# A change to a kernel

A Trainium2 kernel in Tile for eight cores. Each change is traced through the code before it is run; then its result is given, and at the end why.

## The inputs

From the reference program:

~~~python
D_MODEL = 1024
BATCH = 1
SEQ = 256
DEPTH = 2
HEAD_DIM = 64
ROPE_THETA = 10000.0
Q_BLOCK = 128
LN_EPS = 1e-5
A_HEADS = 4
A_KV_RANK = 128
A_IDX_HEADS = 4
A_IDX_DIM = 64
A_TOPK_MAX = 256
B_HEADS = 4
B_BLOCK = 256
B_TOPK_BLOCKS = 3
C_HEADS = 8
C_KV_HEADS = 2
C_WINDOW = 128
N_BRANCH = 3
A_W = A_HEADS * HEAD_DIM
B_W = B_HEADS * HEAD_DIM
C_W = C_HEADS * HEAD_DIM
MIX_W = A_W + B_W + C_W
IN_SIZES = (A_W, A_KV_RANK, A_IDX_HEADS * A_IDX_DIM, A_IDX_DIM, A_IDX_HEADS,
            B_W, B_W, B_W,
            C_W, C_KV_HEADS * HEAD_DIM, C_KV_HEADS * HEAD_DIM,
            N_BRANCH * D_MODEL)
N_IN = sum(IN_SIZES)
N_EXPERTS = 16
N_GROUPS = 4
EXPERTS_PER_GROUP = N_EXPERTS // N_GROUPS
TOP_K = 2
D_EXPERT = 512
DN_ALPHA = (2 * DEPTH) ** 0.25
DN_BETA = (8 * DEPTH) ** -0.25
kernel_name = "hybrid_dsa_moba_swa_groupmoe_deepnorm"
_drawn_inputs = setup_float32
def setup_float32(seed: int = 0) -> dict:
    key = jax.random.key(0)
    ks = jax.random.split(key, 20)
    nrm = lambda k, shape, scale: jax.random.normal(k, shape, jnp.float32) * scale
    w_branch = jnp.concatenate([
        nrm(ks[5], (DEPTH, A_W, D_MODEL), A_W ** -0.5),
        nrm(ks[6], (DEPTH, B_W, D_MODEL), B_W ** -0.5),
        nrm(ks[7], (DEPTH, C_W, D_MODEL), C_W ** -0.5)], axis=1)
    return {
        "x": nrm(ks[0], (BATCH, SEQ, D_MODEL), 1.0),
        "w_in": nrm(ks[1], (DEPTH, D_MODEL, N_IN), D_MODEL ** -0.5),
        "a_w_uk": nrm(ks[2], (DEPTH, A_KV_RANK, HEAD_DIM), A_KV_RANK ** -0.5),
        "a_w_uv": nrm(ks[3], (DEPTH, A_KV_RANK, HEAD_DIM), A_KV_RANK ** -0.5),
        "c_sinks": nrm(ks[4], (DEPTH, C_HEADS), 1.0),
        "w_branch": w_branch,
        "w_o": nrm(ks[8], (DEPTH, D_MODEL, D_MODEL), D_MODEL ** -0.5 * DN_BETA),
        "ln1_g": 1.0 + nrm(ks[9], (DEPTH, D_MODEL), 0.01),
        "ln1_b": nrm(ks[10], (DEPTH, D_MODEL), 0.01),
        "router_w": nrm(ks[11], (D_MODEL, N_EXPERTS), D_MODEL ** -0.5),
        "router_b": nrm(ks[12], (N_EXPERTS,), 0.01),
        "moe_w_gate": nrm(ks[13], (DEPTH, N_EXPERTS, D_MODEL, D_EXPERT), D_MODEL ** -0.5),
        "moe_w_up": nrm(ks[14], (DEPTH, N_EXPERTS, D_MODEL, D_EXPERT), D_MODEL ** -0.5),
        "moe_w_down": nrm(ks[15], (DEPTH, N_EXPERTS, D_EXPERT, D_MODEL), D_EXPERT ** -0.5 * DN_BETA),
        "ln2_g": 1.0 + nrm(ks[16], (DEPTH, D_MODEL), 0.01),
        "ln2_b": nrm(ks[17], (DEPTH, D_MODEL), 0.01),
    }
def setup_float32(seed=0):
    import zlib
    import numpy as np
    out = dict(_drawn_inputs(seed))
    spreads = {}
    factors = {'c_sinks': 8.0, 'ln2_g': 2.929, 'ln2_b': 3.213}
    for name, (base, spread) in spreads.items():
        noise = np.random.default_rng([zlib.crc32(name.encode()), seed]).standard_normal(out[name].shape)
        drawn = base * np.exp(spread * noise) if base else spread * noise
        out[name] = __import__('jax').numpy.asarray(drawn.astype(out[name].dtype))
    for name, factor in factors.items():
        out[name] = (out[name] * factor).astype(out[name].dtype)
    return out
def setup_inputs():
    return {k: jnp.asarray(v).astype(jnp.bfloat16) for k, v in setup_float32(0).items()}
~~~

## The kernel

This version passes the check below. Parts that the changes do not touch are left out, as marked.

~~~python
import numpy as np
import ml_dtypes
from concourse import mybir, bass
F32 = mybir.dt.float32
F16 = mybir.dt.float16
I32 = mybir.dt.int32
BF = mybir.dt.bfloat16
ALU = mybir.AluOpType
ACT = mybir.ActivationFunctionType
AX = mybir.AxisListType
ALPHA = 4.0 ** 0.25
EPS = 1e-5
NEG = -1e30
GROUPS = [list(range(8))]
PE_E, ACT_E, DVE_E, POOL_E, SP_E = (getattr(mybir.EngineType, n) for n in ("PE", "Activation", "DVE", "Pool", "SP"))
CAP = 64
SPL = (0, 384, 512)
ALL = ("core_a", "core_b", "hbm")
# ... lines 19 to 25 stand in the diff
    }
def _tables():
    inv = 1.0 / (10000.0 ** (np.arange(0, 64, 2, dtype=np.float32) / np.float32(64)))
    ang = np.arange(256, dtype=np.float32)[:, None] * inv[None, :].astype(np.float32)
    c, s = np.cos(ang).T.astype(np.float32), np.sin(ang).T.astype(np.float32)
    tk = np.concatenate([c, c, s, s], 0)
# ... lines 32 to 50 left out
    return tk, tq, perm, masks.astype(ml_dtypes.bfloat16)
def kernel(tc, ins, outs):
    nc = tc.nc
    V, S, G, T, SP = nc.vector, nc.scalar, nc.gpsimd, nc.tensor, nc.sync
    tk_np, tq_np, perm_np, masks_np = _tables()
    tk_d = nc.inline_tensor(tk_np, name="tk_tab")
# ... lines 57 to 64 stand in the diff
    qb = pid % 2
    hj = pid // 2
    kvh = pid // 4
    from contextlib import ExitStack
    with ExitStack() as es:
        cpool = es.enter_context(tc.sbuf_pool(name="consts", bufs=1))
        xpool = es.enter_context(tc.sbuf_pool(name="recv", bufs=1))
        wpool = es.enter_context(tc.sbuf_pool(name="weights", bufs=1))
        mpool = es.enter_context(tc.sbuf_pool(name="moew", bufs=1))
        ap = es.enter_context(tc.sbuf_pool(name="acts", bufs=1))
        tp = es.enter_context(tc.sbuf_pool(name="tmps", bufs=2))
# ... lines 76 to 78 left out
        def pst(name, shape, dt=F32):
            return ps_s.tile(shape, dt, name=name, tag="s")
        def pmt(name, shape, dt=F32):
            return ps_m.tile(shape, dt, name=name, tag="m")
        onesb = cpool.tile([128, 128], BF, name="onesb")
        V.memset(onesb[:], 1.0 / 1024.0)
        keep = cpool.tile([128, 512], BF, name="keep")
        G.memset(keep[:], 0.0)
        p_w = ps_w.tile([128, 512], F32, name="p_w")
        last = [None]
        def MM(*a, **k):
            last[0] = T.matmul(*a, **k)
            return last[0]
        def TR(*a, **k):
            last[0] = T.transpose(*a, **k)
            return last[0]
        def after(inst, first):
            tc.add_manual_dep(inst.ins, first.ins.name, mybir.DependencyInfo(mybir.DependencyClass.NoSync, mybir.DependencyReason.DATA))
            return inst
        def warm(n):
            for _ in range(n):
                d = T.matmul(p_w[:], lhsT=onesb[:], rhs=keep[:], start=True, stop=True)
                if last[0] is not None:
                    after(d, last[0])
        warm(5)
        pieces = []
        def load(out, in_):
            d = SP.dma_start(out=out, in_=in_)
            if len(pieces) >= 3:
                tc.add_manual_dep(d.ins, pieces[-3].name, mybir.DependencyInfo(mybir.DependencyClass.Sync, mybir.DependencyReason.DATA))
            pieces.append(d.ins)
            return d
# ... lines 111 to 132 left out
        def dup_weights(l, w, first=None):
            cp = V.tensor_copy if first is None else lambda o, i: after(V.tensor_copy(o, i), first)
            w["ikd"] = wpool.tile([128, 8, 2, 64], BF, name="w_ikd")
            w["kd"] = wpool.tile([128, 8, 2, 2, 64], BF, name="w_kd")
            for t in range(2):
                cp(w["ikd"][:, :, t, :], w["idx"][:, :, 256:320])
            for i in range(2):
                for t in range(2):
                    cp(w["kd"][:, :, i, t, :], w["k"][:, :, i, :])
        def load_w_out(l):
            w = {}
            wb = ins["w_branch"][l]
            w["bc"] = wpool.tile([128, 4, 128], BF, name="w_bc")
            load(w["bc"][:], wb[512:1024].rearrange("(j d) n -> d j n", d=128))
            w["bb"] = wpool.tile([64, 4, 128], BF, name="w_bb")
# ... lines 148 to 155 stand in the diff
            for nm, key, n in (("moe_w_gate", "g", 8), ("moe_w_up", "u", 8), ("moe_w_down", "d", 4)):
                for e in range(2):
                    w[key, e] = mpool.tile([128, n, 4096 // n], BF, name=f"w_m{key}{e}")
                src = [ins[nm][l, e].rearrange("(k p) n -> p k n", p=128) for e in range(2)]
                for h in range(4):
                    for e in range(2):
                        load(w[key, e][:, n // 4 * h:n // 4 * (h + 1), :], src[e][:, n // 4 * h:n // 4 * (h + 1), :])
            return w
        rx = []
        for l in range(2):
            r = {
                "oC": xpool.tile([128, 8, 128], F16, name=f"oCg{l}"),
# ... lines 168 to 178 stand in the diff
        def exchange(l, key, src, **pattern):
            dst = rx[l][key]
            sem = cc.sems[names.index((l, key))]
# ... lines 182 to 188 stand in the diff
        SP.dma_start(out=idb[:], in_=idb_d[:, :])
        masks = cpool.tile([128, 2, 256], BF, name="masks")
        S.dma_start(out=masks[:], in_=masks_d[bass.ds(qb, 1)].rearrange("o p m k -> p (o m) k"))
        wins = [ins["w_in"][l].rearrange("(k p) n -> p k n", p=128) for l in range(2)]
        W = {"idx": load_idx(0, wins[0])}
        idh = cpool.tile([128, 128], F16, name="idh")
        SP.dma_start(out=idh[:], in_=idh_d[:, :])
        tq = cpool.tile([128, 2, 128], F32, name="tq")
        SP.dma_start(out=tq[:], in_=tq_d[:, :, bass.ds(qb * 128, 128)])
        perm = cpool.tile([128, 2, 128], F16, name="perm")
        SP.dma_start(out=perm[:], in_=perm_d[:, :, :])
        tk = cpool.tile([128, 256], F32, name="tk")
        SP.dma_start(out=tk[:], in_=tk_d[:, :])
        load_qkv(0, wins[0], W)
        uk = cpool.tile([128, 2, 64], BF, name="uk")
        SP.dma_start(out=uk[:], in_=ins["a_w_uk"][:, :, :].rearrange("l p d -> p l d"))
        uv = cpool.tile([128, 2, 64], BF, name="uv")
        SP.dma_start(out=uv[:], in_=ins["a_w_uv"][:, :, :].rearrange("l p d -> p l d"))
        sink = cpool.tile([128, 2, 2], BF, name="sink")
        SP.dma_start(out=sink[:], in_=ins["c_sinks"][:, bass.ds(hj * 2, 2)].partition_broadcast(128))
        cmask = cpool.tile([128, 2, 2, 258], BF, name="cmask")
        for l in range(2):
            for u in range(2):
                G.tensor_copy(cmask[:, l, u, 0:256], masks[:, 1, :])
                G.tensor_copy(cmask[:, l, u, 256:257], sink[:, l, u:u + 1])
        ukd = cpool.tile([128, 2, 2, 64], BF, name="ukd")
# ... lines 215 to 234 stand in the diff
        for b in range(2):
# ... lines 236 to 262 stand in the diff
                for i in range(2):
                    for hp in range(2):
                        MM(pp[hp][:], lhsT=perm[64 * hp:64 * hp + 64, i, :], rhs=ab[64 * hp:64 * hp + 64, i], start=(i == 0), stop=(i == 1), tile_position=(64 * hp, 0))
                res = []
                for hp in range(2):
                    r = ap.tile([128, 2, 128], F16, name=f"rot_{nm}{hp}")
                    copies[hp](r[:], pp[hp][:])
                    res.append(r)
                return res
            p_iq = [pmt("p_iq", [128, 128]) for pr in range(2)]
            p_ik = pmt("p_ik", [128, 256])
# ... lines 274 to 290 stand in the diff
            iqr = rotate(ab, "iq", (S.copy, V.tensor_copy))
            iw = tp.tile([128, 4], F32, name="iw")
            S.copy(iw[:], p_iw[:])
# ... lines 294 to 300 stand in the diff
            p_d = [pst("p_d", [128, 2, 256]) for i in range(2)]
            for h in range(4):
                MM(p_d[h // 2][:, h % 2, :], lhsT=iqr[h % 2][:, h // 2, :], rhs=ikr[:], start=True, stop=True)
            for h in range(4):
# ... lines 305 to 308 left out
            for h in range(4):
                (G if h % 2 else V).tensor_scalar(dg[:, h, :], idh[:], iw[:, h:h + 1], None, ALU.mult)
            ck(4)
            kst = ap.tile([128, 3, 256], F16, name="kst")
            V.tensor_tensor(kst[:, 0, :], p_ck[:], tk[:], ALU.mult)
            p_sc = pst("p_sc", [128, 256])
# ... lines 315 to 321 stand in the diff
                V.max(m8[:], src[:])
                V.match_replace(work[:], m8[:], src[:], -3e38)
                src = work
            selm = ap.tile([128, 256], BF, name="selm")
# ... lines 326 to 332 stand in the diff
            abq = ap.tile([128, 2, 2, 128], F16, name="ab_q")
# ... lines 334 to 345 stand in the diff
                ks = tp.tile([128, 256], F32, name="ks")
                S.copy(ks[:], p_kk[:, i, :])
                G.tensor_tensor(kst[:, 1 + i, :], ks[:], tk[:], ALU.mult)
# ... lines 349 to 355 stand in the diff
            qr = rotate(abq, "q", (S.copy, S.copy))
            oC = ap.tile([128, 128], F16, name="oC")
            oB = ap.tile([64, 128], F16, name="oB")
            oA = ap.tile([64, 128], F16, name="oA")
# ... lines 360 to 370 left out
            def softmax(u):
                n = 257 if u < 2 else 256
                p_s = U[u]
                nm = tp.tile([128, 1], F32, name="nm", tag="nm", bufs=4)
# ... lines 375 to 386 left out
            def transposed(u):
                pe, du = U[u]
                p_t = pmt("p_t", [128, 2, 128])
# ... lines 390 to 394 left out
            def output(u):
# ... lines 396 to 398 left out
                for b in range(2):
                    MM(p_o[r0:r0 + 64, :], lhsT=vt[:, b, vidx[u], :], rhs=pts[:, b, :], start=(b == 0), stop=(b == 1), tile_position=(0, r0))
                dst = (oC, oC, oB, oA)[u]
                (V.tensor_copy if u == 3 else S.copy)(dst[r0:r0 + 64, :], p_o[r0:r0 + 64, :])
            th = ap.tile([128, 3, 256], F32, name="th", tag="th")
            p_gs = {}
            def gate(br, k0=0, k1=8):
# ... lines 406 to 412 stand in the diff
            mg = [tp.tile([128, 256], F32, name=f"mg{i}", tag=("z", "t1", "ax")[i], bufs=1) for i in range(3)]
            def branch(i, w, og):
                p = pst("p_br", [128, 256])
                for j in range(4):
                    MM(p[:], lhsT=w[:, j, :], rhs=og[:, 2 * j:2 * j + 2, :], start=(j == 0), stop=(j == 3))
# ... lines 418 to 429 left out
            with tc.high_priority(offset=400):
                MM(U[3][:, 0:256], lhsT=idb[:], rhs=selm[:], start=False, stop=True)
                softmax(3)
            gate(0, 0, 2)
            output(0)
            gate(0, 2, 4)
# ... lines 436 to 443 stand in the diff
            output(2)
            oBg = exchange(l, "oB", oB[:], repeat="R p f -> S p R f")
            with tc.high_priority(offset=400):
                output(3)
            oAg = exchange(l, "oA", oA[:], repeat="R p f -> S p R f")
# ... lines 449 to 451 left out
            warm(1)
            branch(1, WO["bb"], oBg)
            warm(2)
            V.tensor_tensor(mg[2][:], mg[2][:], mg[1][:], ALU.add)
            branch(0, WO["ba"], oAg)
# ... lines 457 to 617 stand in the diff
                        for e in range(2):
# ... lines 619 to 625 stand in the diff
                    V.scalar_tensor_tensor(sg[:, c], sg[:, c], 1.0, p_gu["g"][:, c], ALU.add, ALU.mult)
                    V.tensor_tensor(he[:, c], sg[:, c], p_gu["u"][:, c], ALU.mult)
                def flip(h):
                    hts = range(SPL[h] // 128, SPL[h + 1] // 128)
                    p_h = pmt("p_h", [128, len(hts), 128], F16)
# ... lines 631 to 640 left out
                p_yd = [pmt("p_yd", [128, 512]) for n in range(2)]
                def down(n, h):
                    for ht in range(SPL[h] // 128, SPL[h + 1] // 128):
                        for e in range(2):
                            MM(p_yd[n][64 * e:64 * e + 64, :], lhsT=heT[:, ht, 64 * e:64 * e + 64], rhs=WM["d", e][:, ht, 512 * n:512 * n + 512], start=(ht == 0), stop=(ht == 3), tile_position=(0, 64 * e))
# ... lines 646 to 654 stand in the diff
                down(1, 1)
                ysl = ap.tile([128, 1024], F16, name="ysl")
                for n in range(2):
# ... lines 658 to 703 stand in the diff
~~~

## The check

Each version is built for the chip and then run in the instruction-level simulator with its race detector on. The run must end, and the outputs must be finite and agree with the reference within bounds. A version can fail by a data race, a semaphore race, a deadlock, NaN or inf, wrong values, a read of memory that it has not written, or a refusal by the build. The simulator fills memory that was never written with NaN and refuses most reads of bytes that still belong to an earlier tile. Tile gives a tile its slot at its first write; tiles of one tag take their slots in the order in which the code first writes them, while other ready work may be reordered; a deadlock over slots is found when the kernel is built.

## Change 1, to the kernel above

~~~diff
--- before.py
+++ after.py
@@ -19,7 +19,6 @@
 def input_shard_spec():
     return {
         "w_branch": (None, None, ALL),
-        "w_o": (None, ALL, None),
         "moe_w_gate": (None, ALL, None, None),
         "moe_w_up": (None, ALL, None, None),
         "moe_w_down": (None, ALL, None, None),
@@ -57,8 +56,10 @@
     tq_d = nc.inline_tensor(tq_np, name="tq_tab")
     perm_d = nc.inline_tensor(perm_np, name="perm_tab")
     masks_d = nc.inline_tensor(masks_np, name="mask_tab")
-    tri_d = nc.inline_tensor(np.triu(np.ones((128, 128), np.float16)), name="tri_tab")
-    iota_d = nc.inline_tensor(np.tile(np.arange(1, 65, dtype=np.float32), (128, 1)), name="iota_tab")
+    t = np.arange(128) % 32
+    tri_d = nc.inline_tensor((np.arange(32)[:, None] <= t[None, :]).astype(np.float16), name="tri_tab")
+    blk_d = nc.inline_tensor((t[:, None] == t[None, :]).astype(np.float32) / 1024, name="blk_tab")
+    iota_d = nc.inline_tensor(np.tile(np.arange(1, 65, dtype=np.float16), (128, 1)), name="iota_tab")
     idb_d = nc.inline_tensor(np.eye(128, dtype=np.float32).astype(ml_dtypes.bfloat16), name="idb_tab")
     idh_d = nc.inline_tensor(np.eye(128, dtype=np.float16), name="idh_tab")
     pid = nc.partition_id()
@@ -148,8 +149,10 @@
             load(w["bb"][:], wb[256:512].rearrange("(j d) n -> d j n", d=64))
             w["ba"] = wpool.tile([64, 4, 128], BF, name="w_ba")
             load(w["ba"][:], wb[0:256].rearrange("(j d) n -> d j n", d=64))
-            w["o"] = wpool.tile([128, 1024], BF, name="w_o")
-            load(w["o"][:], ins["w_o"][l])
+            w["o"] = wpool.tile([128, 8, 1024], BF, name="w_o")
+            wo = ins["w_o"][l].rearrange("(r p) n -> p r n", p=128)
+            for h in range(4):
+                load(w["o"][:, 2 * h:2 * h + 2, :], wo[:, 2 * h:2 * h + 2, :])
             return w
         def load_w_moe(l):
             w = {}
@@ -168,11 +171,12 @@
                 "oB": xpool.tile([64, 8, 128], F16, name=f"oBg{l}"),
                 "oA": xpool.tile([64, 8, 128], F16, name=f"oAg{l}"),
             }
-            for h in range(2):
-                r["m", h] = xpool.tile([128, 8, 128], F16, name=f"ym{l}{h}")
+            r["m"] = xpool.tile([128, 8, 32], F16, name=f"mr{l}")
+            r["x1"] = xpool.tile([128, 8, 256], F16, name=f"x1r{l}")
+            r["c"] = xpool.tile([128, 8, 16], F16, name=f"cr{l}")
+            for h in range(2):
                 r["y", h] = xpool.tile([128, 8, 128], F16, name=f"yr{l}{h}")
-                r["x1", h] = xpool.tile([128, 4, 256], F16, name=f"x1T{l}{h}")
-                r["x2", h] = xpool.tile([128, 4, 256], F16, name=f"x2T{h}") if l == 0 else xpool.tile([32, 8, 512], BF, name=f"fa{h}")
+                r["x2", h] = xpool.tile([128, 4, 256], F16, name=f"x2T{h}") if l == 0 else xpool.tile([64, 8, 256], BF, name=f"fa{h}")
             rx.append(r)
         names = [(l, k) for l in range(2) for k in rx[l]]
         cc = es.enter_context(tc.collective(replica_groups=GROUPS, shared_outs=[rx[l][k][:] for l, k in names], sems=len(names)))
@@ -182,7 +186,7 @@
             inc = cc.remote_dma_broadcast_einops(dst[:], src, remote_sem=sem, **pattern)
             cc.wait_inc(sem, inc, acquire=[dst[:]])
             return dst
-        xtok = ap.tile([128, 2, 1024], BF, name="xtok")
+        xtok = ap.tile([128, 2, 1024], BF, name="xtok", tag="xtok")
         for b in range(2):
             load(xtok[:, b, :], ins["x"][0, b * 128:(b + 1) * 128, :])
         idb = cpool.tile([128, 128], BF, name="idb")
@@ -215,20 +219,28 @@
         for t in range(2):
             G.tensor_copy(ukd[:, :, t, :], uk[:])
         load_g(0, wins[0], W)
-        lnr = cpool.tile([64, 128], BF, name="lnr")
+        xraw = cpool.tile([128, 256], BF, name="xraw")
+        lnt = cpool.tile([128, 4, 2, 256], BF, name="lnt")
+        for q in range(4):
+            SP.dma_start(out=xraw[32 * q:32 * q + 32, :], in_=ins["x"][0, bass.ds(pid * 32, 32), 256 * q:256 * q + 256])
+        blk = cpool.tile([128, 128], F32, name="blk")
+        SP.dma_start(out=blk[:], in_=blk_d[:, :])
         for i, nm in enumerate(("ln1_g", "ln1_b", "ln2_g", "ln2_b")):
-            SP.dma_start(out=lnr[16 * i:16 * i + 16, :], in_=ins[nm][:, :].rearrange("l (k p) -> (l k) p", p=128))
+            for q in range(4):
+                SP.dma_start(out=lnt[32 * q:32 * q + 32, i], in_=ins[nm][:, 256 * q:256 * q + 256].partition_broadcast(32))
         rw = cpool.tile([128, 8, 16], BF, name="rw")
         SP.dma_start(out=rw[:], in_=ins["router_w"][:, :].rearrange("(k p) e -> p k e", p=128))
         rbh = cpool.tile([128, 16], BF, name="rbh")
         SP.dma_start(out=rbh[:], in_=ins["router_b"][:].partition_broadcast(128))
         rb = cpool.tile([128, 16], F32, name="rb")
-        tri = cpool.tile([128, 128], F16, name="tri")
+        tri = cpool.tile([32, 128], F16, name="tri")
         SP.dma_start(out=tri[:], in_=tri_d[:, :])
-        iota = cpool.tile([128, 64], F32, name="iota")
+        iota = cpool.tile([128, 64], F16, name="iota")
         SP.dma_start(out=iota[:], in_=iota_d[:, :])
-        ones1 = cpool.tile([128, 128], F16, name="ones1")
+        ones1 = cpool.tile([32, 128], F16, name="ones1")
         G.memset(ones1[:], 1.0)
+        i2 = cpool.tile([128, 9, 2], F16, name="i2")
+        G.memset(i2[:], 0.0)
         WO = load_w_out(0)
         WM = load_w_moe(0)
         xT = [ap.tile([128, 4, 256], F16, name=f"xT{h}") for h in range(2)]
@@ -236,27 +248,25 @@
             for h in range(2):
                 pt = pmt("ps_xT", [128, 4, 128], BF)
                 for k in range(4):
-                    TR(pt[:, k, :], xtok[:, b, (4 * h + k) * 128:(4 * h + k + 1) * 128], idb[:])
+                    TR(pt[:, k, :], xtok[:, b, (2 * k + h) * 128:(2 * k + h + 1) * 128], idb[:])
                 (S.copy if h else V.tensor_copy)(xT[h][:, :, b * 128:(b + 1) * 128], pt[:])
         warm(5)
-        xown = ap.tile([128, 8, 32], F32, name="xown")
-        lnp = cpool.tile([128, 4, 2, 8], F32, name="lnp")
-        def ln_params(first):
-            p_ln = pmt("p_ln", [128, 64], BF)
-            after(TR(p_ln[:], lnr[:], idb[0:64, 0:64]), first)
-            S.copy(lnp[:].rearrange("p i l k -> p (i l k)"), p_ln[:])
-            after(V.tensor_scalar(rb[:], rbh[:], 2.0, None, ALU.mult), first)
+        xown = ap.tile([128, 256], F32, name="xown")
+        S.copy(xown[:], xraw[:])
+        V.tensor_scalar(rb[:], rbh[:], 2.0, None, ALU.mult)
         def mixer(l, xT, W, WO):
             qs = bass.ds(qb * 128, 128)
-            xTq = ap.tile([128, 8, 128], F16, name="xTq")
-            for h in range(2):
-                V.tensor_copy(xTq[:, 4 * h:4 * h + 4], xT[h][:, :, qs])
+            xTq = ap.tile([128, 2, 4, 128], F16, name="xTq")
+            for h in range(2):
+                V.tensor_copy(xTq[:, h], xT[h][:, :, qs])
+            EV, OD = (0, 2, 4, 6), (1, 3, 5, 7)
+            KS = EV + OD
             def xk(k):
-                return xT[k // 4][:, k % 4, :]
+                return xT[k % 2][:, k // 2, :]
             def xq(k):
-                return xTq[:, k, :]
+                return xTq[:, k % 2, k // 2, :]
             def xb(b, k):
-                return xT[k // 4][:, k % 4, b * 128:(b + 1) * 128]
+                return xT[k % 2][:, k // 2, b * 128:(b + 1) * 128]
             wi = W["idx"]
             def rotate(ab, nm, copies):
                 pp = [pmt("p_rot", [128, 2, 128]) for hp in range(2)]
@@ -274,17 +284,17 @@
             p_iw = pst("p_iw", [128, 4])
             for h in range(2):
                 for pr in range(2):
-                    for k in range(4 * h, 4 * h + 4):
+                    for k in (EV, OD)[h]:
                         MM(p_iq[pr][:], lhsT=wi[:, k, 128 * pr:128 + 128 * pr], rhs=xq(k), start=(k == 0), stop=(k == 7))
                 if h == 0:
-                    for k in range(4):
+                    for k in EV:
                         MM(p_ik[:], lhsT=W["ikd"][:, k].rearrange("p t d -> p (t d)"), rhs=xk(k), start=(k == 0), stop=False)
             ab = ap.tile([128, 2, 2, 128], F16, name="ab_iq")
             for pr in range(2):
                 V.tensor_tensor(ab[:, :, pr], p_iq[pr][:].unsqueeze(1).to_broadcast([128, 2, 128]), tq[:], ALU.mult)
-            for k in range(4, 8):
+            for k in OD:
                 MM(p_ik[:], lhsT=W["ikd"][:, k].rearrange("p t d -> p (t d)"), rhs=xk(k), start=False, stop=(k == 7))
-            for k in range(8):
+            for k in KS:
                 MM(p_iw[:], lhsT=xq(k), rhs=wi[:, k, 320:324], start=(k == 0), stop=(k == 7))
             ikr = ap.tile([128, 256], F16, name="ikr")
             V.tensor_tensor(ikr[:], p_ik[:], tk[:], ALU.mult)
@@ -294,7 +304,7 @@
             dg = ap.tile([128, 4, 128], F16, name="dg")
             p_ck = pmt("p_ck", [128, 256])
             def ck(k0):
-                for k in range(k0, k0 + 4):
+                for k in KS[k0:k0 + 4]:
                     MM(p_ck[:], lhsT=W["kd"][:, k, 0].rearrange("p t d -> p (t d)"), rhs=xk(k), start=(k == 0), stop=(k == 7))
             ck(0)
             rl = ap.tile([128, 4, 256], F16, name="rl", tag="rl")
@@ -315,7 +325,7 @@
             MM(p_sc[:], lhsT=idb[:], rhs=masks[:, 0, :], start=True, stop=False)
             for i, h in enumerate((0, 1, 2, 3)):
                 MM(p_sc[:], lhsT=dg[:, h, :], rhs=rl[:, h, :], start=False, stop=(i == 3))
-            work = ap.tile([128, 256], F32, name="work")
+            work = ap.tile([128, 256], F32, name="work", tag="work")
             src = p_sc
             for it in range(8):
                 m8 = tp.tile([128, 8], F32, name="m8")
@@ -326,7 +336,7 @@
             V.tensor_scalar(selm[:], work[:], -2e38, NEG, ALU.is_gt, ALU.mult)
             p_q = pmt("p_q", [128, 2, 128])
             for pr in range(2):
-                for k in range(8):
+                for k in KS:
                     MM(p_q[:, pr, :], lhsT=W["q"][:, k, 2 * pr:2 * pr + 2, :].rearrange("p h d -> p (h d)"), rhs=xq(k), start=(k == 0), stop=(k == 7))
             qf = tp.tile([128, 2, 128], F32, name="qf", bufs=1)
             S.copy(qf[:], p_q[:])
@@ -334,12 +344,12 @@
             for i in range(2):
                 G.tensor_tensor(abq[:, i], qf[:], tq[:, i:i + 1, :].to_broadcast([128, 2, 128]), ALU.mult)
             p_ac = pmt("p_ac", [128, 256])
-            for k in range(8):
+            for k in KS:
                 MM(p_ac[:], lhsT=W["ac"][:, k, :], rhs=xk(k), start=(k == 0), stop=(k == 7))
             ac = ap.tile([128, 256], F16, name="ac")
             S.copy(ac[:], p_ac[:])
             p_kk = pmt("p_kk", [128, 2, 256])
-            for k in range(8):
+            for k in KS:
                 MM(p_kk[:, 0, :], lhsT=W["kd"][:, k, 1].rearrange("p t d -> p (t d)"), rhs=xk(k), start=(k == 0), stop=(k == 7))
             MM(p_kk[:, 1, :], lhsT=ukd[:, l].rearrange("p t d -> p (t d)"), rhs=ac[:], start=True, stop=True)
             for i in range(2):
@@ -349,7 +359,7 @@
             vt = ap.tile([128, 2, 3, 64], F16, name="vt")
             p_v = pmt("p_v", [128, 2, 3, 64])
             for b in range(2):
-                for k in range(8):
+                for k in KS:
                     MM(p_v[:, b, 0:2, :], lhsT=xb(b, k), rhs=W["v"][:, k, :, :], start=(k == 0), stop=(k == 7))
                 MM(p_v[:, b, 2, :], lhsT=ac[:, b * 128:(b + 1) * 128], rhs=uv[:, l, :], start=True, stop=True)
             S.copy(vt[:], p_v[:])
@@ -406,7 +416,7 @@
                 if k0 == 0:
                     p_gs[br] = (pst if br == 0 else pmt)("p_g", [128, 256])
                 p_g = p_gs[br]
-                for k in range(k0, k1):
+                for k in KS[k0:k1]:
                     MM(p_g[:], lhsT=W["g"][:, k, br, :], rhs=xk(k), start=(k == 0), stop=(k == 7))
                 if k1 == 8:
                     S.activation(th[:, br, :], p_g[:], ACT.Tanh, scale=0.5)
@@ -436,8 +446,6 @@
             output(1)
             oCg = exchange(l, "oC", oC[:], repeat="R p f -> S p R f")
             transposed(2)
-            if l == 0:
-                ln_params(last[0])
             with tc.high_priority(offset=400):
                 transposed(3)
             gate(0, 4, 6)
@@ -457,161 +465,135 @@
             mT = ap.tile([128, 256], F16, name="mT")
             V.tensor_tensor(mT[:], mg[2][:], mg[0][:], ALU.add)
             warm(2)
-            ys = spread("ysm", lambda out, ct: MM(out, lhsT=WO["o"][:, ct * 128:(ct + 1) * 128], rhs=mT[:], start=True, stop=True))
-            warm(7)
-            return reduce_tokens(l, "m", ys)
-        def spread(nm, mm):
+            mr = exchange(l, "m", mT[:].rearrange("p (s t) -> p s t", s=8), rearrange="R p s f -> s p R f")
+            p_y = pst("p_y", [128, 256])
+            for r in range(8):
+                for q in range(4):
+                    MM(p_y[32 * q:32 * q + 32, :], lhsT=mr[:, r, :], rhs=WO["o"][:, r, 256 * q:256 * q + 256], start=(r == 0), stop=(r == 7), tile_position=(0, 32 * q))
+            return p_y
+        def spread(nm, ysl, oT):
             ys = []
             for h in range(2):
-                y = ap.tile([128, 8, 4, 32], F16, name=f"{nm}{h}")
+                y = ap.tile([128, 8, 128], F16, name=f"{nm}{h}")
                 for c in range(2):
-                    p_y2 = pmt("p_y2", [128, 2, 256])
-                    for i in range(2):
-                        mm(p_y2[:, i, :], 4 * h + 2 * c + i)
-                    dst = y[:, :, 2 * c:2 * c + 2, :].rearrange("p s c t -> p c s t")
-                    (V.tensor_copy if c else S.copy)(dst, p_y2[:].rearrange("p c (s t) -> p c s t", s=8))
+                    p_y2 = pmt("p_y2", [128, 4, 128])
+                    for s in range(4):
+                        for q in range(4):
+                            a = 256 * q + 128 * h
+                            MM(p_y2[32 * q:32 * q + 32, s, :], lhsT=oT[:, 32 * (4 * c + s):32 * (4 * c + s) + 32], rhs=ysl[:, a:a + 128], start=True, stop=True, tile_position=(0, 32 * q))
+                    (V.tensor_copy if c else S.copy)(y[:, 4 * c:4 * c + 4], p_y2[:])
                 ys.append(y)
             return ys
-        def reduce_tokens(l, key, ys):
-            res = []
-            yr = [exchange(l, (key, h), ys[h][:].rearrange("p s c t -> p s (c t)"), rearrange="R p s f -> s p R f") for h in range(2)]
-            for h in range(2):
-                p_z = pst("p_z", [128, 4, 32])
+        def ln(p_y, xown, gi, l, out, xo, nwarm=16):
+            g, b = lnt[:, gi, l], lnt[:, gi + 1, l]
+            ax = tp.tile([128, 256], F32, name="ax", tag="ax", bufs=1)
+            S.mul(ax[:], xown[:], ALPHA)
+            z = tp.tile([128, 256], F32, name="z", tag="z", bufs=1)
+            zz = tp.tile([128, 256], F32, name="zz", tag="t1", bufs=1)
+            st = tp.tile([128, 2], F32, name="st", bufs=1)
+            p_st = pmt("p_st", [128, 2])
+            V.scalar_tensor_tensor(z[:], p_y, 0.5, ax[:], ALU.mult, ALU.add, accum_out=st[:, 0:1])
+            S.activation(zz[:], z[:], ACT.Square, accum_out=st[:, 1:2])
+            MM(p_st[:], lhsT=blk[:], rhs=st[:], start=True, stop=True)
+            warm(nwarm)
+            ms = tp.tile([128, 2], F32, name="ms", bufs=1)
+            S.copy(ms[:], p_st[:])
+            t1 = tp.tile([128, 256], F32, name="lt", tag="ax", bufs=1)
+            G.tensor_scalar(t1[:], z[:], ms[:, 0:1], None, ALU.subtract)
+            G.tensor_tensor(t1[:], t1[:], g, ALU.mult)
+            w = [tp.tile([128, 1], F32, name=f"lw{i}", bufs=1) for i in range(5)]
+            hi = tp.tile([128, 1], I32, name="rs_h", bufs=1)
+            msq, var, nhv, y, q = (a[:] for a in w)
+            V.scalar_tensor_tensor(msq, ms[:, 0:1], -1.0, ms[:, 0:1], ALU.mult, ALU.mult)
+            V.scalar_tensor_tensor(var, ms[:, 1:2], EPS, msq, ALU.add, ALU.add)
+            V.tensor_scalar(hi[:], var.bitcast(I32), 1, None, ALU.logical_shift_right)
+            V.tensor_scalar(nhv, var, -0.5, None, ALU.mult)
+            V.tensor_scalar(y.bitcast(I32), hi[:], -1, 0x5F3759DF, ALU.mult, ALU.add)
+            for it in range(2):
+                V.tensor_scalar(q, y, y, nhv, ALU.mult, ALU.mult)
+                V.scalar_tensor_tensor(y, q, 1.5, y, ALU.add, ALU.mult)
+            end = V.scalar_tensor_tensor(out, t1[:], y, b, ALU.mult, ALU.add)
+            if xo is not None:
+                V.scalar_tensor_tensor(xo[:], t1[:], y, b, ALU.mult, ALU.add)
+            return end
+        def flipped(x, nm):
+            xs = []
+            for h in range(2):
+                p_t = pmt("p_xt", [128, 128], F16)
+                TR(p_t[:], x[:, 128 * h:128 * h + 128], idh[:])
+                t = ap.tile([128, 4, 32], F16, name=f"xs_{nm}{h}")
+                (V.tensor_copy if h else S.copy)(t[:].rearrange("p q t -> p (q t)"), p_t[:])
+                xs.append(t)
+            return xs
+        def moe(l, x1, WM):
+            own = bass.ds(pid * 2, 2)
+            xt1 = exchange(l, "x1", x1[:], repeat="R p f -> S p R f")
+            xs = flipped(x1, "x1")
+            p_r = pmt("p_r", [128, 16])
+            for h in range(2):
+                for q in range(4):
+                    for i in range(4):
+                        MM(p_r[32 * i:32 * i + 32, :], lhsT=xs[h][:, q, :], rhs=rw[:, 2 * q + h, :], start=(h + q == 0), stop=(h + q == 4), tile_position=(0, 32 * i))
+            warm(5)
+            th = tp.tile([128, 16], F32, name="rth")
+            sel = tp.tile([128, 16], F32, name="sel")
+            mx = tp.tile([128, 4, 2], F32, name="mx")
+            mn = tp.tile([128, 4, 2], F32, name="mn")
+            t1 = tp.tile([128, 4, 4], F32, name="rt")
+            gm = tp.tile([128, 1], F32, name="gm")
+            aff = tp.tile([128, 16], F32, name="aff")
+            ind = tp.tile([128, 4, 4], F32, name="ind")
+            cw = tp.tile([128, 16], F32, name="cw")
+            den = tp.tile([128, 1], F32, name="den")
+            co = tp.tile([128, 16], F16, name="co")
+            S.activation(th[:], p_r[:], ACT.Tanh, scale=0.5)
+            V.tensor_tensor(sel[:], th[:], rb[:], ALU.add)
+            s4 = sel[:].rearrange("p (g e) -> p g e", g=4)
+            V.tensor_tensor(mn[:], s4[:, :, 0:2], s4[:, :, 2:4], ALU.min)
+            V.tensor_tensor(mx[:], s4[:, :, 0:2], s4[:, :, 2:4], ALU.max)
+            V.tensor_scalar(aff[:], th[:], 0.5, 0.5, ALU.mult, ALU.add)
+            V.tensor_tensor(t1[:, 2], mn[:, :, 0], mn[:, :, 1], ALU.max)
+            V.tensor_tensor(t1[:, 1], mx[:, :, 0], mx[:, :, 1], ALU.min)
+            V.tensor_tensor(t1[:, 0], mx[:, :, 0], mx[:, :, 1], ALU.max)
+            V.tensor_tensor(t1[:, 1], t1[:, 1], t1[:, 2], ALU.max)
+            V.tensor_tensor(t1[:, 3], t1[:, 0], t1[:, 1], ALU.add)
+            V.tensor_tensor(ind[:], s4, t1[:, 1].unsqueeze(2).to_broadcast([128, 4, 4]), ALU.is_ge)
+            V.tensor_reduce(gm[:], t1[:, 3], AX.X, ALU.max)
+            V.tensor_tensor(ind[:].rearrange("p g e -> p (g e)"), ind[:].rearrange("p g e -> p (g e)"), aff[:], ALU.mult)
+            V.scalar_tensor_tensor(cw[:].rearrange("p (g e) -> p g e", g=4), t1[:, 3].unsqueeze(2).to_broadcast([128, 4, 4]), gm[:], ind[:], ALU.is_ge, ALU.mult, accum_out=den[:])
+            V.reciprocal(den[:], den[:])
+            V.tensor_scalar(co[:], cw[:], den[:], None, ALU.mult)
+            cr = exchange(l, "c", co[:], repeat="R p f -> S p R f")
+            warm(5)
+            c2 = tp.tile([128, 8, 2], F16, name="c2")
+            pos = tp.tile([128, 8, 2], F16, name="pos")
+            cnt = tp.tile([128, 2], I32, name="cnt")
+            p_pos = pmt("p_pos", [128, 9, 2])
+            V.tensor_scalar(i2[:, 0:8], cr[:, :, own], 0.0, None, ALU.is_gt)
+            V.tensor_copy(c2[:], cr[:, :, own])
+            MM(p_pos[:], lhsT=tri[:], rhs=i2[0:32], start=True, stop=False)
+            for r in range(8):
+                MM(p_pos[:, r + 1:9, :], lhsT=ones1[:], rhs=i2[0:32, r:r + 1, :].to_broadcast([32, 8 - r, 2]), start=False, stop=(r == 7))
+            V.tensor_tensor(pos[:], p_pos[:, 0:8], i2[:, 0:8], ALU.mult)
+            def experts(pos, first):
+                oh = ap.tile([128, 8, 2, 64], F16, name="oh", tag="xtok")
+                p_x = [pmt("p_xs", [128, 2, 128]) for q in range(4)]
+                for q in range(4):
+                    MM(p_x[q][:].rearrange("p h s -> p (h s)"), lhsT=onesb[0:32, :], rhs=keep[0:32, 0:256], start=True, stop=False)
+                for r in range(0, 8, 2):
+                    V.tensor_tensor(oh[:, r:r + 2], iota[:].unsqueeze(1).unsqueeze(1).to_broadcast([128, 2, 2, 64]), pos[:, r:r + 2].unsqueeze(3).to_broadcast([128, 2, 2, 64]), ALU.is_equal)
+                if first:
+                    V.tensor_reduce(cnt[:, 0:1], p_pos[:, 8], AX.X, ALU.max)
                 for r in range(8):
-                    MM(p_z[:], lhsT=idh[:], rhs=yr[h][:, r, :], start=(r == 0), stop=(r == 7))
-                res.append(p_z)
-            return res
-        def ln(p_y, xown, gi, par, nwarm=16):
-            g, b = par[gi], par[gi + 1]
-            ax = tp.tile([128, 8, 32], F32, name="ax", tag="ax", bufs=1)
-            S.mul(ax[:], xown[:], ALPHA)
-            z = tp.tile([128, 8, 32], F32, name="z", tag="z", bufs=1)
-            zb = tp.tile([128, 2, 8, 32], BF, name="zb", bufs=1)
-            p_st = pmt("p_st", [128, 2, 32])
-            for h in range(2):
-                hs = slice(4 * h, 4 * h + 4)
-                V.scalar_tensor_tensor(z[:, hs], p_y[h][:], 0.5, ax[:, hs], ALU.mult, ALU.add)
-                S.activation(zb[:, 1, hs], z[:, hs], ACT.Square)
-                V.tensor_copy(zb[:, 0, hs], z[:, hs])
-            for ct in range(8):
-                MM(p_st[:], lhsT=onesb[:], rhs=zb[:, :, ct, :], start=(ct == 0), stop=(ct == 7))
-            warm(nwarm)
-            msq = tp.tile([128, 32], F32, name="msq", bufs=1)
-            S.activation(msq[:], p_st[:, 0], ACT.Square)
-            mean = tp.tile([128, 32], F32, name="mean", bufs=1)
-            S.copy(mean[:], p_st[:, 0])
-            t1 = tp.tile([128, 8, 32], F32, name="t1", tag="t1", bufs=1)
-            G.tensor_tensor(t1[:], z[:], mean[:].unsqueeze(1).to_broadcast([128, 8, 32]), ALU.subtract)
-            G.tensor_tensor(t1[:], t1[:], g.unsqueeze(2).to_broadcast([128, 8, 32]), ALU.mult)
-            var = tp.tile([128, 32], F32, name="var", bufs=1)
-            V.scalar_tensor_tensor(var[:], p_st[:, 1], EPS, msq[:], ALU.add, ALU.subtract)
-            y = tp.tile([128, 32], F32, name="rs_y", bufs=1)
-            hi = tp.tile([128, 32], I32, name="rs_h", bufs=1)
-            V.tensor_scalar(hi[:], var[:].bitcast(I32), 1, None, ALU.logical_shift_right)
-            V.tensor_scalar(y[:].bitcast(I32), hi[:], -1, 0x5F3759DF, ALU.mult, ALU.add)
-            q = tp.tile([128, 32], F32, name="rs_q", bufs=1)
-            for it in range(2):
-                V.scalar_tensor_tensor(q[:], y[:], -0.5, y[:], ALU.mult, ALU.mult)
-                V.tensor_tensor(q[:], q[:], var[:], ALU.mult)
-                V.scalar_tensor_tensor(y[:], q[:], 1.5, y[:], ALU.add, ALU.mult)
-            return t1, y, b
-        def ln_out(t1, y, b, h, out):
-            hs = slice(4 * h, 4 * h + 4)
-            V.tensor_tensor(t1[:, hs], t1[:, hs], y[:].unsqueeze(1).to_broadcast([128, 4, 32]), ALU.mult)
-            return V.tensor_tensor(out, t1[:, hs], b[:, hs].unsqueeze(2).to_broadcast([128, 4, 32]), ALU.add)
-        def gather_x(l, t1, y, b, nm):
-            xg = []
-            for h in range(2):
-                xs = ap.tile([128, 4, 32], F16, name=f"xs_{nm}{h}")
-                end = ln_out(t1, y, b, h, xs[:])
-                xg.append(exchange(l, (nm, h), xs[:], repeat="R p k t -> S p k (R t)"))
-            if (l, nm) == (0, "x2"):
-                dup_weights(1, W, end)
-            xo = ap.tile([128, 8, 32], F32, name="xo_" + nm)
-            V.tensor_tensor(xo[:], t1[:], b.unsqueeze(2).to_broadcast([128, 8, 32]), ALU.add)
-            return xg, xo
-        def moe(l, x1T, WM):
-            own = bass.ds(pid * 2, 2)
-            grp = bass.ds(hj, 1)
-            p_r = pmt("p_r", [128, 2, 16])
-            for b in range(2):
-                for k in range(8):
-                    MM(p_r[:, b, :], lhsT=x1T[k // 4][:, k % 4, b * 128:(b + 1) * 128], rhs=rw[:, k, :], start=(k == 0), stop=(k == 7))
-            xt1 = ap.tile([128, 2, 1024], F16, name="xt1", tag="xtok")
-            for b in range(2):
-                for h in range(2):
-                    p_x = (pst, pmt)[h]("p_x", [128, 4, 128], F16)
-                    for k in range(4):
-                        TR(p_x[:, k, :], x1T[h][:, k, b * 128:(b + 1) * 128], idh[:])
-                    S.copy(xt1[:, b, 512 * h:512 * h + 512], p_x[:].rearrange("p k t -> p (k t)"))
-            warm(5)
-            th = tp.tile([128, 2, 16], F32, name="rth")
-            sel = tp.tile([128, 2, 16], F32, name="sel")
-            mx = tp.tile([128, 8, 2], F32, name="mx")
-            mn = tp.tile([128, 8, 2], F32, name="mn")
-            t1 = tp.tile([128, 4, 8], F32, name="rt")
-            gm = tp.tile([128, 2], F32, name="gm")
-            geo = tp.tile([128, 2, 2], F32, name="geo")
-            i2 = tp.tile([128, 2, 2], F16, name="i2")
-            pos = tp.tile([128, 2, 2], F32, name="pos")
-            p_pos = pmt("p_pos", [128, 2, 2])
-            def pg(i):
-                return t1[:, i].rearrange("p (b g) -> p b g", b=2)
-            with tc.high_priority(offset=0):
-                S.activation(th[:], p_r[:], ACT.Tanh, scale=0.5)
-                V.tensor_tensor(sel[:], th[:], rb[:].unsqueeze(1).to_broadcast([128, 2, 16]), ALU.add)
-                s8 = sel[:].rearrange("p b (g e) -> p (b g) e", g=4)
-                V.tensor_tensor(mn[:], s8[:, :, 0:2], s8[:, :, 2:4], ALU.min)
-                V.tensor_tensor(mx[:], s8[:, :, 0:2], s8[:, :, 2:4], ALU.max)
-                V.tensor_tensor(t1[:, 2], mn[:, :, 0], mn[:, :, 1], ALU.max)
-                V.tensor_tensor(t1[:, 1], mx[:, :, 0], mx[:, :, 1], ALU.min)
-                V.tensor_tensor(t1[:, 0], mx[:, :, 0], mx[:, :, 1], ALU.max)
-                V.tensor_tensor(t1[:, 1], t1[:, 1], t1[:, 2], ALU.max)
-                V.tensor_tensor(t1[:, 3], t1[:, 0], t1[:, 1], ALU.add)
-                V.tensor_reduce(gm[:], pg(3), AX.X, ALU.max)
-                V.tensor_tensor(geo[:], sel[:, :, own], pg(1)[:, :, grp].to_broadcast([128, 2, 2]), ALU.is_ge)
-                for b in range(2):
-                    V.scalar_tensor_tensor(i2[:, b, :], pg(3)[:, b, grp].to_broadcast([128, 2]), gm[:, b:b + 1], geo[:, b, :], ALU.is_ge, ALU.mult)
-                MM(p_pos[:].rearrange("p b e -> p (b e)"), lhsT=tri[:], rhs=i2[:].rearrange("p b e -> p (b e)"), start=True, stop=False)
-                MM(p_pos[:, 1, :], lhsT=ones1[:], rhs=i2[:, 0, :], start=False, stop=True)
-                V.tensor_tensor(pos[:], p_pos[:], i2[:], ALU.mult)
-            p_n = pmt("p_n", [128, 2])
-            for b in range(2):
-                MM(p_n[:], lhsT=ones1[:], rhs=i2[:, b, :], start=(b == 0), stop=(b == 1))
-            warm(1)
-            c2 = tp.tile([128, 2, 2], F32, name="c2")
-            cnt = tp.tile([128, 2], I32, name="cnt")
-            def weights():
-                aff = tp.tile([128, 2, 16], F32, name="aff")
-                V.tensor_scalar(aff[:], th[:], 0.5, 0.5, ALU.mult, ALU.add)
-                ing = tp.tile([128, 2, 4], F32, name="ing")
-                V.tensor_tensor(ing[:], pg(3), gm[:].unsqueeze(2).to_broadcast([128, 2, 4]), ALU.is_ge)
-                ind = tp.tile([128, 8, 4], F32, name="ind")
-                V.tensor_tensor(ind[:], s8, t1[:, 1].unsqueeze(2).to_broadcast([128, 8, 4]), ALU.is_ge)
-                V.tensor_tensor(ind[:], ind[:], ing[:].rearrange("p b g -> p (b g)").unsqueeze(2).to_broadcast([128, 8, 4]), ALU.mult)
-                cw = tp.tile([128, 2, 16], F32, name="cw")
-                V.tensor_tensor(cw[:], aff[:], ind[:].rearrange("p (b g) e -> p b (g e)", b=2), ALU.mult)
-                den = tp.tile([128, 2], F32, name="den")
-                V.tensor_reduce(den[:], cw[:], AX.X, ALU.add)
-                V.reciprocal(den[:], den[:])
-                V.tensor_tensor(c2[:], cw[:, :, own], den[:].unsqueeze(2).to_broadcast([128, 2, 2]), ALU.mult)
-            def experts(pos, first):
-                oh = ap.tile([128, 4, 64], F16, name="oh")
-                V.tensor_tensor(oh[:], iota[:].unsqueeze(1).to_broadcast([128, 4, 64]), pos[:].rearrange("p b e -> p (b e)").unsqueeze(2).to_broadcast([128, 4, 64]), ALU.is_equal)
-                if first:
-                    V.tensor_reduce(cnt[:, 0:1], p_n[:], AX.X, ALU.max)
-                    weights()
-                ohv = oh[:].rearrange("p (b e) s -> p b (e s)", b=2)
+                    for h in range(2):
+                        for q in range(4):
+                            MM(p_x[q][:, h, :], lhsT=xt1[32 * q:32 * q + 32, r, 128 * h:128 * h + 128], rhs=oh[32 * q:32 * q + 32, r].rearrange("p e s -> p (e s)"), start=False, stop=(r == 7 and h == 1), tile_position=(32 * q, 0))
                 xs = ap.tile([128, 8, 128], F16, name="xsel", tag="rl")
-                for h in range(2):
-                    p_x = pst("p_xs", [128, 4, 128])
-                    for k in range(4):
-                        for b in range(2):
-                            MM(p_x[:, k, :], lhsT=xt1[:, b, (4 * h + k) * 128:(4 * h + k + 1) * 128], rhs=ohv[:, b], start=(b == 0), stop=(b == 1))
-                    (V.tensor_copy if h else S.copy)(xs[:, 4 * h:4 * h + 4], p_x[:])
+                for q in range(4):
+                    (V.tensor_copy if q % 2 else S.copy)(xs[:, 2 * q:2 * q + 2], p_x[q][:])
                 warm(1)
-                ohc = ap.tile([128, 4, 64], F16, name="ohc")
-                G.tensor_tensor(ohc[:], oh[:], c2[:].rearrange("p b e -> p (b e)").unsqueeze(2).to_broadcast([128, 4, 64]), ALU.mult)
+                ohc = ap.tile([32, 8, 2, 64], F16, name="ohc")
+                G.tensor_tensor(ohc[:], oh[0:32], c2[0:32].unsqueeze(3).to_broadcast([32, 8, 2, 64]), ALU.mult)
                 p_gu = {"g": pst("p_g", [128, 512]), "u": pst("p_u", [128, 512])}
                 def gu(key, h):
                     for k in range(8):
@@ -619,7 +601,7 @@
                             MM(p_gu[key][64 * e:64 * e + 64, SPL[h]:SPL[h + 1]], lhsT=xs[:, k, 64 * e:64 * e + 64], rhs=WM[key, e][:, k, SPL[h]:SPL[h + 1]], start=(k == 0), stop=(k == 7), tile_position=(0, 64 * e))
                 sg = ap.tile([128, 512], F32, name="mth", tag="th")
                 he = ap.tile([128, 512], F16, name="he")
-                heT = ap.tile([128, 4, 128], F16, name="heT")
+                heT = ap.tile([128, 4, 128], F16, name="heT", tag="work")
                 def act(h):
                     c = slice(SPL[h], SPL[h + 1])
                     S.activation(sg[:, c], p_gu["g"][:, c], ACT.Tanh, scale=0.5)
@@ -646,9 +628,9 @@
                 down(0, 0)
                 down(1, 0)
                 flip(1)
-                p_ot = pst("p_ot", [128, 2, 128], F16)
-                for b in range(2):
-                    TR(p_ot[:, b, :], ohc[:].rearrange("p (b e) s -> p b (e s)", b=2)[:, b], idh[:])
+                p_ot = pst("p_ot", [128, 8, 32], F16)
+                for r in range(8):
+                    TR(p_ot[:, r, :], ohc[:, r].rearrange("p e s -> p (e s)"), idh[0:32, 0:32])
                 oT = ap.tile([128, 256], F16, name="oT")
                 V.tensor_copy(oT[:], p_ot[:].rearrange("p b t -> p (b t)"))
                 down(0, 1)
@@ -658,46 +640,47 @@
                     (V.tensor_copy if n else S.copy)(ysl[:, 512 * n:512 * n + 512], p_yd[n][:])
                 return ysl, oT
             ysl, oT = experts(pos, True)
-            ys = spread("ysy", lambda out, ct: MM(out, lhsT=ysl[:, ct * 128:(ct + 1) * 128], rhs=oT[:], start=True, stop=True))
+            ys = spread("ysy", ysl, oT)
             longest = nc.values_load(cnt[0:1, 0:1], engines=(PE_E, ACT_E, DVE_E, POOL_E, SP_E), min_val=0, max_val=256)
             with tc.If(longest > CAP):
                 with tc.For_i(0, 256 // CAP - 1, 1) as i:
                     V.tensor_scalar(pos[:], pos[:], float(-CAP), None, ALU.add)
                     ysl2, oT2 = experts(pos, False)
-                    more = spread("ysm", lambda out, ct: MM(out, lhsT=ysl2[:, ct * 128:(ct + 1) * 128], rhs=oT2[:], start=True, stop=True))
+                    more = spread("ysm", ysl2, oT2)
                     for h in range(2):
                         V.tensor_tensor(ys[h][:], ys[h][:], more[h][:], ALU.add)
-            return reduce_tokens(l, "y", ys)
+            yr = [exchange(l, ("y", h), ys[h][:], rearrange="R p s f -> s p R f") for h in range(2)]
+            p_z = pst("p_z", [128, 2, 128])
+            for h in range(2):
+                for r in range(8):
+                    MM(p_z[:, h, :], lhsT=idh[:], rhs=yr[h][:, r, :], start=(r == 0), stop=(r == 7))
+            return p_z[:].rearrange("p h c -> p (h c)")
         for l in range(2):
-            lnv = [lnp[:, i, l, :] for i in range(4)]
             if l == 0:
-                for h in range(2):
-                    xo = V.tensor_copy(xown[:, 4 * h:4 * h + 4], xT[h][:, :, bass.ds(pid * 32, 32)])
-                dup_weights(0, W, xo)
+                dup_weights(0, W)
             with tc.manual_schedule(engines={PE_E}):
                 p_y = mixer(l, xT, W, WO)
-                t1, y, bb = ln(p_y, xown, 0, lnv)
-                x1T, x1own = gather_x(l, t1, y, bb, "x1")
+                x1 = ap.tile([128, 256], F16, name="x1")
+                x1own = ap.tile([128, 256], F32, name="x1own")
+                ln(p_y[:], xown, 0, l, x1[:], x1own)
                 if l == 0:
                     W = {"idx": load_idx(1, wins[1])}
                     load_qkv(1, wins[1], W)
                     load_g(1, wins[1], W)
                     WO = load_w_out(1)
             with tc.manual_schedule(engines={PE_E, DVE_E}):
-                p_z = moe(l, x1T, WM)
+                p_z = moe(l, x1, WM)
                 if l == 0:
                     WM = load_w_moe(1)
-                t1, y, bb = ln(p_z, x1own, 2, lnv, 16 if l == 0 else 11)
+                x2 = ap.tile([128, 256], F16 if l == 0 else BF, name=f"x2{l}")
+                end = ln(p_z, x1own, 2, l, x2[:], xown if l == 0 else None, 16 if l == 0 else 2)
+                if l == 0:
+                    xs = flipped(x2, "x2")
             if l == 0:
-                xT, xown = gather_x(l, t1, y, bb, "x2")
+                xT = [exchange(0, ("x2", h), xs[h][:], repeat="R p k t -> S p k (R t)") for h in range(2)]
+                dup_weights(1, W, end)
             else:
                 for h in range(2):
-                    xf = ap.tile([128, 4, 32], BF, name=f"xf{h}")
-                    ln_out(t1, y, bb, h, xf[:])
-                    p_f = pmt("p_f", [32, 4, 128], BF)
-                    for c in range(4):
-                        TR(p_f[:, c, :], xf[:, c, :], idb[:])
-                    fin = ap.tile([32, 512], BF, name=f"fin{h}")
-                    (V.tensor_copy if h else S.copy)(fin[:], p_f[:].rearrange("t c d -> t (c d)"))
-                    fa = exchange(l, ("x2", h), fin[:], repeat="R p f -> S p R f")
-                    SP.dma_start(out=outs[0][0, :, 512 * h:512 * h + 512].rearrange("(r t) d -> t r d", t=32), in_=fa[:])
+                    fa = exchange(l, ("x2", h), x2[64 * h:64 * h + 64], repeat="R p f -> S p R f")
+                    for q in range(2):
+                        SP.dma_start(out=outs[0][0, :, 512 * h + 256 * q:512 * h + 256 * q + 256].rearrange("(r t) d -> t r d", t=32), in_=fa[32 * q:32 * q + 32])
~~~

### Trace

1. The hunks in order.
- `w_o` leaves the shard spec, so each core holds all of it.
- Tables: `tri` becomes [32,128], `blk` is new, `iota` becomes F16.
- `w["o"]` becomes [128,8,1024].
- Receive buffers: `m` [128,8,32], `x1` [128,8,256], `c` [128,8,16], and a smaller last-layer `x2`.
- `xtok` and `work` get tags that `oh` and `heT` share.
- New constants: `xraw`, `lnt`, `i2`.
- The k order becomes evens then odds, through `EV`, `OD` and `KS`.
- The output projection moves behind an exchange.
- `spread`, `ln`, `moe` and `experts` use a layout of 32 tokens by 4 column quarters on the partitions.
- The ends of both layers use `flipped`, or direct stores.

2. k order. `TR(pt[:, k, :], xtok[..., (2 * k + h) * 128 ...])` puts feature chunk 2k+h in `xT[h][:, k]`. `xk(k)` reads `xT[k % 2][:, k // 2]`: k=0 gives xT[0][:,0], k=5 gives xT[1][:,2], which is chunk 5, and k=7 gives xT[1][:,3]. `KS` begins with 0 and ends with 7, so the flags `k == 0` and `k == 7` still mark the first and last matmul. `gate` and `ck` slice `KS`, so their pieces join without overlap.

3. Second-layer `xT`. `flipped` transposes columns 128h..128h+127 of a [128,256] tile whose partition is 32q+t and whose column means feature 256q+c. The result holds, for each (q,t), feature 256q+128h+c, which is chunk 2q+h. `xs[h][:, q, :]` agrees with step 2 and with `rw[:, 2 * q + h, :]`.

4. Projection. `"R p s f -> s p R f"` delivers, for the 32 own tokens, `mr[:, r, :]` with feature 128r+p. `wo` is split as `(r p)`, so the chunks match. For each q the output goes to partitions 32q..32q+31 with `tile_position=(0, 32 * q)`. These are column tiles of one bank, which the Trainium skill's PSUM page allows at once. `start` at r=0 clears only the written quadrant.

5. `ln`. Are the moments taken over all 1024 columns? `st` holds sums of 256 columns per (q,t). `blk` is 1/1024 where t agrees, so the fp32 matmul adds four quarters. Both columns of `st` are written, one by V and one by S, before it is read. `msq` is minus the mean squared, `var` adds EPS, `nhv` is minus half of `var`, and each round computes (q+1.5)·y. The tag `ax` goes from `ax` to `lt` after the read by `z`, and `zz` takes `t1` after `mg[1]` is done. `lnt` is filled by 16 loads, for i 0..3 and q 0..3, covering all 128 partitions.

6. Routing. `p_r` writes four copies of 32 tokens at column tiles 32i; `start` occurs at h=q=0 and `stop` at h=1, q=3. The min and max steps run over 4 groups of 4, and `gm` is the maximum of the 4 group sums. `den` comes from `accum_out` beside `ALU.mult`; the Trainium skill does not say which operation that accumulator uses, and a sum is what the code needs. Selected affinities are positive sigmoids, so `cr > 0` recovers the choice.

7. Positions. `tri` gives inclusive counts within a block of 32. Trip r=0 adds its block's total to columns 1..8, r=3 to 4..8 and r=7 to column 8 only; the broadcast length 8-r equals 9-(r+1). Column 8 of `i2` is zero from `G.memset`, so `p_pos[:, 8]` is the total. All values are at most 256 and exact in F16. All 128 partitions carry copies, as `oh[32 * q:...]` needs.

8. Gather. For q=2, h=1 the stationary operand is `xt1[64:96, r, 128:256]`, features 640..767, which is chunk 5; `xs[:, 4:6]` takes both halves of `p_x[2]`. The zeroing matmul writes 0 over 256 columns because `keep` is zero, so every later `start=False` adds, for either h.

9. Row tiles. Can the zeroing, with K=32 at row 0, meet row tile q in the same bank? The skill says that two row tiles may not write one bank together, and that Tile leaves such a pair to queue order. The zero for bank 3 is followed by the q=0 accumulation, which uses the same rows 0..31 as that zero and therefore streams after it. Matmuls start in order, so q=3 starts later still, and the skill states that they complete in program order. The first accumulation also waits for the DVE's `oh`. An overlap at the drain is not fully excluded by the printed lines; it remains the main doubt.

10. Slots of tag "m". `p_x` has four live tiles, and `p_pos` is still to be read by the `cnt` reduction. If the fourth zero must wait for the slot of `p_pos`, its release needs only DVE work: `pos`, four `oh` writes and `cnt`, none of which reads `p_x`. So the PE wait ends when there are four slots. With three it would lock, since `p_x[0]` is released only after matmuls behind the blocked one. The pool's count stands in left-out lines 76 to 78, so it stays open and is not counted as a fault.

11. Expert tail. `TR(p_ot[:, r, :], ...)` turns [32,128] into [128,32] with a 32×32 identity. `spread` takes 32 tokens of `oT` and 128 columns at 256q+128h; the four s trips use disjoint columns and each is a single complete product, so clearing bits does no harm. `p_z[:, h, c]` then matches the `ln` layout. In the loop, `pos` drops by 64 per trip and zeros go negative, never matching `iota` from 1.

12. Shared tags. `oh` takes 2 KiB of `xtok`'s 4 KiB after its transposes. `heT` and `work` are both 1024 bytes per partition, and `work` is last read for `selm`, before `moe`. `w_o` grows by 14 KiB while the `ym` buffers free 8 KiB; `lnt` adds 4 KiB. The whole sum needs left-out lines.

13. Output and exchanges. `x2[64 * h:...]` holds quarters 2h and 2h+1, and the stores go to columns 512h+256q. Every exchanged key has its own buffer and semaphore per layer, taken from `names`. `dup_weights(1, W, end)` has its `end`, returned by `ln`.

14. Weighing. Indices, layouts and group flags close throughout, and no certain fault appears. The riskiest new access is the zeroing of `p_x[q]` from row tile 0 before row tile q adds to it; the q=0 accumulation on the same rows, with in-order matmuls, closes it in practice. After it come the unseen slot count and space total. The forecast is a pass, with a bank conflict as the likeliest alternative.

Verdict before the run: it passes the check (chance of passing: 64 in 100).

### Result

The version failed with a data race.

~~~text
concourse.bass_interp.WorkerRaceCondition: Worker process crashed during simulation: 1 (exit code 1), 2 (exit code 1), 3 (exit code 1), 4 (exit code 1), 5 (exit code 1), 6 (exit code 1), 7 (exit code 1)
Worker 1 raised bass_rust.PsumBankConflict: PSUM bank conflict (core 0): PE WRITE(p_xs_903) and the earlier PE WRITE(p_xs_903) both use PSUM bank 4, partitions 0-31, and nothing orders them: the earlier instruction is PE instruction #609 and engine PE is only synchronized with PE instructions through #605. PSUM collision: two Tensor Engine matmuls from different row tiles (stationary operands at SBUF partitions 0 and 32, tiling mode 32x128) write the same PSUM bank quadrant (partitions 0-127 and 0-127) without ordering. The PE array runs different row tiles of one tiling mode concurrently; on  [cut]
Prior Instruction I-907 :  PE Matmult out=[dt.float32@p_xs_903_set:[[256, 128], [1, 256]]] in=[dt.bfloat16@keep_130_set:[[512, 32], [1, 256]], dt.bfloat16@onesb_128_set:[[128, 32], [1, 128]]] start_tensor_calc=True stop_tensor_calc=False tile_size=(32, 128) tile_position=(0, 0) ldweights=False  layer=timed_kernel
Current Instruction I-916 :  PE Matmult out=[dt.float32@p_xs_903_set:[[256, 128], [1, 128]]] in=[dt.float16@oh_901_set+32768:[[1024, 32], [1, 128]], dt.float16@x1r0_142_set+65536:[[2048, 32], [1, 128]]] start_tensor_calc=False stop_tensor_calc=False tile_size=(32, 128) tile_position=(32, 0) ldweights=False  layer=timed_kernel
Prior Instruction Traceback:
File "kernel.py", line 672, in kernel
p_z = moe(l, x1, WM)
File "kernel.py", line 642, in moe
ysl, oT = experts(pos, True)
File "kernel.py", line 582, in experts
MM(p_x[q][:].rearrange("p h s -> p (h s)"), lhsT=onesb[0:32, :], rhs=keep[0:32, 0:256], start=True, stop=False)
~~~

## Trying a fix

Step 9 names the pair: the zeroing matmul from row tile 0 (I-907, PE #609) and the first q=1 gather from row tile 32 (I-916) both write `p_xs_903`, bank 4, with PE synchronized only through #605. A repair must give each `p_x[q]` bank one row tile; moving the zeroing there suffices.

~~~diff
--- before.py
+++ after.py
@@ -580,5 +580,5 @@
                 p_x = [pmt("p_xs", [128, 2, 128]) for q in range(4)]
                 for q in range(4):
-                    MM(p_x[q][:].rearrange("p h s -> p (h s)"), lhsT=onesb[0:32, :], rhs=keep[0:32, 0:256], start=True, stop=False)
+                    MM(p_x[q][:].rearrange("p h s -> p (h s)"), lhsT=onesb[32 * q:32 * q + 32, :], rhs=keep[32 * q:32 * q + 32, 0:256], start=True, stop=False, tile_position=(32 * q, 0))
                 for r in range(0, 8, 2):
                     V.tensor_tensor(oh[:, r:r + 2], iota[:].unsqueeze(1).unsqueeze(1).to_broadcast([128, 2, 2, 64]), pos[:, r:r + 2].unsqueeze(3).to_broadcast([128, 2, 2, 64]), ALU.is_equal)
~~~

Zeroing and accumulation of `p_x[q]` now both use rows 32q to 32q+31, so queue order suffices within each bank. `onesb` and `keep` are filled on all 128 partitions, so the product stays zero, and no space is added. The other printed K=32 groups, `p_pos` and `p_ot`, stay on row tile 0. The remaining risk is a later fault that this early stop hid, in the `x2` exchanges, the overflow loop or the numbers. Chance of passing: 84 in 100.

The patched version passed the check.

The pass confirms that the zeroing from rows `32 * q` removes the conflict and that no later fault was hidden on the paths that the run took, in the simulator; the patched version was not run on a chip. The patch cures the fault: each `p_x[q]` now has one row tile, the zeros and the flags are unchanged, and nothing of the change is given up. It adds no wait. One row tile for each bank is not the only possible repair, as the try's "must" has it: a wait for the completion of the zeroing matmul would also order the two writes. The printed code shows no other place to mend.

## Why change 1 failed

The rule comes from the message and the Trainium skill's PSUM page: different row tiles of one tiling mode may not write the same bank quadrant at once, and software must order them. The wait for `oh` orders PE after DVE, not after PE's own zero.

Before the change, the matmuls into `p_x` took all 128 rows of `xt1` and `ohv` and started their own groups, with no separate zeroing, so no second row tile wrote the bank.

On a chip an overlap would give `PSUM_COLLISION` or wrong sums, as the skill measured. Whether these two writes would overlap, with other matmuls between them, is not run.

The trace in hindsight. Step 9 went wrong. It found the right pair but argued it away before leaving it as the main doubt: "The zero for bank 3 is followed by the q=0 accumulation, which uses the same rows 0..31 as that zero and therefore streams after it."

That accumulation writes `p_x[0]`, another tile, and no semaphore makes it wait until the zeros of `p_x[1]` to `p_x[3]` are written. That it streams after a zero on the same rows holds, but this is not such a wait. Ordered starts and ordered completions were taken to mean that writes do not overlap. The skill's TensorE page states the same order and still shows row tiles running together, about 4 ns apart. The wait for `oh` was counted as help, though `oh` reads nothing that the zeros write.

Comparing the row position of every writer of `p_x[q]` would have shown 0 against 32, 64 and 96. `rotate` in the same kernel keeps `pp[hp]` to a single row tile, its `start` matmul included.

Step 14 repeated the error with "closes it in practice". The slot doubt of step 10 did not come true: the patched version keeps four `p_xs` tiles.

To carry over. When a change writes PSUM from row tiles, check that all matmuls of one tiling mode into a given bank quadrant, the zeroing one included, have the same row position or are ordered by a wait for completion or an explicit drain, since PE queue order alone does not order writes from different row tiles of one tiling mode.
